# A change to a kernel

A Trainium2 kernel in raw Bass. Each change is traced through the code before it is run; then its result is given, and at the end why.

## The inputs

From the reference program:

~~~python
D_MODEL = 1024
BATCH = 1
SEQ = 512
DEPTH = 2
GRID_W = 64
CTX_LEN = 256
EPS = 1e-6
FOURIER_HEADS = 4
FOURIER_HEAD_DIM = D_MODEL // 8
FOURIER_WIDTH = FOURIER_HEADS * FOURIER_HEAD_DIM
HEAD_DIM = 64
N_Q_HEADS = (D_MODEL // 2) // HEAD_DIM
N_KV_HEADS = 2
GQA_GROUP = N_Q_HEADS // N_KV_HEADS
ATTN_WIDTH = N_Q_HEADS * HEAD_DIM
KV_WIDTH = N_KV_HEADS * HEAD_DIM
Q_END = FOURIER_WIDTH + ATTN_WIDTH
IN_WIDTH = Q_END + 2 * KV_WIDTH
MIX_WIDTH = FOURIER_WIDTH + ATTN_WIDTH
WINDOW = 128
BLOCK = 128
ROPE_THETA = 10000.0
POOL_WINDOWS = (2, 4, 8, 16)
POOL_GROUP = D_MODEL // len(POOL_WINDOWS)
FFN_HIDDEN = ((-(-8 * D_MODEL // 3)) + 255) // 256 * 256
N_EVEN = (DEPTH + 1) // 2
N_ODD = DEPTH // 2
DEPTH_2 = 1
MEM_LEN = 256
NSA_HEADS = 8
NSA_KV_HEADS = 2
NSA_GROUP = NSA_HEADS // NSA_KV_HEADS
SB_HEADS = 8
MIX_WIDTH_2 = (NSA_HEADS + SB_HEADS) * HEAD_DIM
CMP_LEN = 32
CMP_STRIDE = 16
CMP_HIDDEN = 256
SEL_BLOCK = 64
SEL_TOPK = 16
WINDOW_2 = 512
Q_BLOCK = 128
def setup_inputs(seed=0):
    out = dict(first_inputs(seed))
    for name, value in second_inputs(seed + 1).items():
        if name != "x":
            out[name + "_2"] = value
    return out
def setup_inputs(seed=0):
    import zlib
    import numpy as np
    out = dict(_drawn_inputs(seed))
    spreads = {}
    factors = {'ctx': 3.263,
     'norm_mix_g': 3.261,
     'attn_sink': 64.0,
     'nsa_q_norm_2': 8.0,
     'nsa_kc_norm_2': 8.0,
     'nsa_ks_norm_2': 8.0,
     'nsa_kw_norm_2': 8.0,
     'cmp_pos_k_2': 8.0,
     'cmp_pos_v_2': 3.285,
     'mem_x_norm_2': 8.0,
     'mem_kv_norm_2': 8.0,
     'mem_q_norm_2': 8.0,
     'mem_k_norm_2': 8.0,
     'ffn2_norm_2': 3.237}
    for name, (base, spread) in spreads.items():
        noise = np.random.default_rng([zlib.crc32(name.encode()), seed]).standard_normal(out[name].shape)
        drawn = base * np.exp(spread * noise) if base else spread * noise
        out[name] = __import__('jax').numpy.asarray(drawn.astype(out[name].dtype))
    for name, factor in factors.items():
        out[name] = (out[name] * factor).astype(out[name].dtype)
    return out
~~~

## The kernel

This version passes the check below. Parts that the changes do not touch are left out, as marked.

~~~python
from contextlib import ExitStack
import numpy as np
import concourse.bass as bass
from concourse import mybir
ALU = mybir.AluOpType
ACT = mybir.ActivationFunctionType
AXX = mybir.AxisListType.X
F32 = mybir.dt.float32
F32R = mybir.dt.float32r
BF16 = mybir.dt.bfloat16
I32 = mybir.dt.int32
P = 128
T = 512
NC = 8
# ... lines 15 to 18 left out
NCMP = 31
# ... lines 20 to 50 left out
    def up(self, *keys):
        return self._raise(1, keys)
# ... lines 53 to 56 left out
class Unit:
    def __init__(self, kind, src, tag):
        self.kind, self.src, self.tag = kind, src, tag
        self.kc, self.cols = src.shape[1], src.shape[2]
def weight_units(A):
    units = []
    def w_cols(tag, w, c0, cols, k0=0, kc=NC):
        units.append(Unit("w", w[k0 * P:(k0 + kc) * P, c0:c0 + cols].rearrange("(k p) n -> p k n", p=P), tag))
# ... lines 65 to 80 left out
    def ffn(f, w1, w3, w2, extra=()):
# ... lines 82 to 87 left out
        for g in range(4):
            for s, (k0, kc) in enumerate(((0, 8), (8, 7), (15, 7))):
                w_cols((f, 2, g, s), w2, g * 256, 256, k0, kc)
# ... lines 91 to 97 left out
    for n, c0 in enumerate((0, 256, 512)):
        w_cols(("q2", n), wi, c0, 256)
    cmp_ = [(("cmp", z, k), A[n][0], 0, 256, 8 * k) for z, n in enumerate(("cmp_w1_k_2", "cmp_w1_v_2")) for k in range(2)]
    for tag, c0, cols in (("ks", 768, 256), ("kw", 1024, 128), ("vw", 1152, 152), (("sq", 0), 1304, 256), (("sq", 1), 1560, 256),
                          (("sk", 0), 1816, 256), (("sk", 1), 2072, 256), (("sv", 0), 2328, 256), (("sv", 1), 2584, 256)):
        w_cols(tag, wi, c0, cols)
# ... lines 104 to 111 left out
class Job:
    def __init__(self, name, n, heads, width, at, scores, masks, values, group):
        self.name, self.n, self.par, self.heads, self.width, self.at = name, n, n % 2, heads, width, at
        self.scores, self.masks, self.values = scores, masks, values
        self.groups = [values[b:b + group] for b in range(0, len(values), group)]
# ... lines 117 to 120 left out
def program(nc, A, out, tables):
    ctx = ExitStack()
    with ctx:
        def signal(name):
            return Signal(ctx.enter_context(nc.semaphore(name)), tables.setdefault(name, {}))
        MM, ST, SC, PT, AO = (signal(n) for n in ("pe_product", "pe_statistic", "pe_scores", "pe_turned", "pe_attended"))
        WHI, AX, AE, EX, AF = (signal(n) for n in ("act_weight_hi", "act_split", "act_copied", "act_exp", "act_function"))
        WLO, VX, VE, VS, VA, VF = (signal(n) for n in ("dve_weight_lo", "dve_split", "dve_copied", "dve_softmax",
# ... lines 129 to 134 left out
        def sb(name, shape, dt=F32, stack=ctx):
            return stack.enter_context(nc.sbuf_tensor(name, shape, dt))
        def sbr(name, shape, dt=F32):
            return ctx.enter_context(nc.sbuf_tensor(name, shape, dt, side="right"))
        ps = ctx.enter_context(nc.psum_tensor("ps", [P, 8 * 512], F32))
        pb = [ps[:, i * 512:(i + 1) * 512] for i in range(8)]
        xh = sb("xh", [P, NC, T], F32R)
        xl = sb("xl", [P, NC, T], F32R)
# ... lines 143 to 166 left out
        part = ExitStack()
# ... lines 168 to 174 left out
        part = ExitStack()
# ... lines 176 to 201 left out
            part.close()
        second = ExitStack()
        w2c = acc[:, 0:512].rearrange("p (z c n) -> p z c n", z=2, c=2)
        b2c = acc[:, 512:1024]
        C2S2 = sb("C2S2", [P, 1280], F32, second)
        C2, S2 = C2S2[:, 0:T], C2S2[:, T:2 * T]
        q2 = sb("q2", [P, 4, T], F32, second)
        ksT = sb("ksT", [P, 2, T], F32, second)
        kwT = sb("kwT", [P, 2, T], F32, second)
        v2s = sb("v2s", [P, 4, 256], F32, second)
        v2w = sb("v2w", [P, 4, 256], F32, second)
        gts = sb("gts", [P, 4, 24], F32, second)
        qsT = sb("qsT", [P, 4, T], F32, second)
        ksbT = sb("ksbT", [P, 4, T], F32, second)
        vsb = sb("vsb", [P, 4, T], F32, second)
        kcC = sb("kcC", [P, 2 * NCMP], F32, second)
        vcC = sb("vcC", [32, 256], F32, second)
        hid = sb("hid", [P, 2, 2 * NCMP], F32, second)
        part = ExitStack()
        kcr = sb("kcr", [P, 2, T], F32, part)
        kb = sb("kb", [P, 16, 2 * NCMP], F32, part)
        kbh = sb("kbh", [P, 16, 2 * NCMP], F32R, part)
        kbl = sb("kbl", [P, 16, 2 * NCMP], F32R, part)
        rsm = sb("rsm", [P, T], F32, part)
        rcol = sb("rcol", [P, 4], F32, part)
        sel = sb("sel", [P, T], F32, part)
        hidt = sb("hidt", [P, 256], F32, part)
        part.close()
        part = ExitStack()
        pr2 = sb("pr2", [P, 2, 4, T], F32, part)
        pt2 = sb("pt2", [P, 2, 4 * T], F32, part)
        part.close()
        second.close()
        part = ExitStack()
        qm = sb("qm", [P, 2, T], F32, part)
        pr3 = sb("pr3", [P, 2, 4, LC], F32, part)
        pt3 = sb("pt3", [P, 2, 2 * T], F32, part)
# ... lines 239 to 260 left out
        of = {u.tag: i for i, u in enumerate(units) if u.kind == "w"}
# ... lines 262 to 264 left out
        before = {c: chunks[i - 1] for i, c in enumerate(chunks) if i}
# ... lines 266 to 269 left out
        def halves(u):
            s, n = place[u] % 2, units[u].kc * units[u].cols
            return [w[s][:, 0:n].rearrange("p (k n) -> p k n", k=units[u].kc) for w in (wh, wl)]
        at = {"act": 0, "dve": 0}
        def act_weights(e, u):
            while at["act"] < len(worder) and worder[at["act"]] <= u:
                k, i = at["act"], worder[at["act"]]
                n = units[i].kc * units[i].cols
# ... lines 278 to 282 left out
        def dve_units(e, u):
            while at["dve"] <= u:
# ... lines 285 to 287 left out
                if units[i].kind == "w":
                    n, s = units[i].kc * units[i].cols, place[i] % 2
                    e.wait_ge(*WHI[i])
                    e.tensor_tensor(wl[s][:, 0:n], r[:, 0:n], wh[s][:, 0:n].bitcast(F32), ALU.subtract).then_inc(*WLO.up(i))
                elif units[i].kind == "ada":
# ... lines 293 to 306 left out
        def dve_quarter(e, i, q):
            assert at["dve"] == i
            w = units[i].kc * units[i].cols // 4
# ... lines 310 to 312 left out
            if q == 3:
                m.then_inc(*WLO.up(i))
# ... lines 315 to 317 left out
        def act_ahead(e, u):
            act_weights(e, next_w(u) if next_w(u) - u <= 3 else u)
        def dve_ahead(e, u):
            dve_units(e, next_w(u) if next_w(u) - u <= 3 else u)
        def pe_modulation(e, layer, j, bank=7):
# ... lines 323 to 328 left out
        def dve_modulation(e, layer, j, bank=7):
# ... lines 330 to 343 left out
        def mm3(e, dst, ah, al, bh, bl, start, stop):
            e.matmul(dst, ah, bh, start=start, stop=False)
            e.matmul(dst, ah, bl, start=False, stop=False)
            return e.matmul(dst, al, bh, start=False, stop=stop)
        def split_ready(e, stage, k):
            e.wait_ge(*VX[stage, k])
        def pe_proj(e, bank, u, col, src_h, src_l, stage=None, nk=NC, k0=0, start=True, stop=True, n=T, kw=0):
            hi, lo = halves(u)
            for k in range(nk):
                if stage is not None:
                    split_ready(e, stage, k0 + k)
                m = mm3(e, pb[bank][:, 0:n], hi[:, kw + k, col:col + P], lo[:, kw + k, col:col + P], src_h[:, k0 + k, 0:n],
                        src_l[:, k0 + k, 0:n], start and k == 0, stop and k == nk - 1)
            return m
        def pe_proj2(e, banks, u, src_h, src_l, stage, keys):
            hi, lo = halves(u)
            for k in range(NC):
                e.wait_ge(*AX[stage, k])
                for cc in range(2):
                    for w in (hi, lo):
                        e.matmul(pb[banks[cc]], w[:, k, cc * P:(cc + 1) * P], src_h[:, k, :], start=k == 0 and w is hi, stop=False)
                split_ready(e, stage, k)
                for cc in range(2):
# ... lines 367 to 377 stand in the diff
            nb, ind = (n + P - 1) // P, cst[:, 256:384:64] if heads == 2 else k_("one")
            for b in range(nb):
                w, o = min(P, n - b * P), at + b * heads
                m = e.matmul(pb[7][0:w, o:o + heads], src[:, b * P:b * P + w], ind, start=True, stop=True)
            m.then_inc(*ST.up(("sums", key)))
        def act_root(e, key, i, heads, n, mean, at=0):
            nb = (n + P - 1) // P
            w = P if nb > 1 else n
            e.wait_ge(*ST["sums", key])
            e.activation(hs[0:w, i, 0:nb * heads], pb[7][0:w, at:at + nb * heads], ACT.Sqrt,
                         bias=cst[0:w, CST["eps"]:CST["eps"] + 1], scale=1.0 / mean).then_inc(*AF.up(("root", key)))
# ... lines 389 to 411 left out
        def pe_spread(e, key, i, heads, n, bank, o=0):
# ... lines 413 to 420 left out
        def act_squares(e, key, src, n, ready, tmp_free, ssum_free):
            e.wait_ge(*ready)
            for c in range(NC):
# ... lines 424 to 427 left out
                else:
                    if c > 2:
                        e.wait_ge(*VF["square", key, c - 2])
                    elif tmp_free:
# ... lines 432 to 439 left out
        def act_norm(e, key, dh, n, shift):
            for c in range(NC):
# ... lines 442 to 444 left out
                else:
                    m = e.activation(dh[:, c, 0:n], tmp[c % 3][:, 0:n], ACT.Identity, bias=shift(c))
# ... lines 447 to 470 left out
        def dve_head_scaled(e, key, src, gain, n, bank=6):
# ... lines 472 to 474 left out
        def pe_head_spread(e, key, i, n, bank=6):
# ... lines 476 to 479 left out
        def dve_rope(e, key, i, src, cos, sin, scale, n=T, bank=5):
            e.wait_ge(*ST["rot", key])
            e.scalar_tensor_tensor(out=tmp[i][:, 0:n], in0=pb[bank][:, 0:n], scalar=scale, in1=sin, op0=ALU.mult,
                                   op1=ALU.mult).then_inc(*VF.up(("rotated", key)))
            e.scalar_tensor_tensor(out=src, in0=src, scalar=scale, in1=cos, op0=ALU.mult, op1=ALU.mult).then_inc(
                *VF.up(("rope a", key)))
            e.wait_ge(*VF["rope a", key])
            e.tensor_tensor(src, src, tmp[i][:, 0:n], ALU.add).then_inc(*VF.up(("rope", key)))
# ... lines 488 to 491 left out
        def turned(J, k):
            return (VE if k % 2 else AE)[J.name, "turn", k]
# ... lines 494 to 586 left out
        def dve_turn(e, J, banks=(4, 5, 7)):
            for i, (k, src, dst) in enumerate(turn_parts(J, 1, banks)):
# ... lines 589 to 591 left out
                e.tensor_copy(dst, src).then_inc(*VE.up((J.name, "turn", k)))
        def pe_attend(e, J):
            i = 0
            for k, group in score_groups(J):
                e.wait_ge(*turned(J, k))
                for col, w, v in group:
                    turned_ = pts[J.name][0:w, J.par, i * J.heads * P:(i + 1) * J.heads * P]
                    for o in range(2):
                        m = e.matmul(pb[6][o * 64:(o + 1) * 64, 0:J.heads * 64], v[:, o * 64:(o + 1) * 64],
                                     turned_.rearrange("p (a o q) -> p o a q", o=2, q=P)[:, o],
                                     start=J.first and i == 0, stop=J.last and i == len(J.values) - 1)
# ... lines 603 to 626 left out
        def act_split_x(e, key, c, gain, dh=xh):
            e.activation(dh[:, c, :], xT[:, c, :], ACT.Identity, scale=gain).then_inc(*AX.up((key, c)))
        def dve_split_x(e, key, c, gain, dh=xh, dl=xl):
# ... lines 630 to 632 left out
        def sp_unit(e, i):
            u = units[i]
            if i > 1:
                if units[i - 2].kind == "w":
                    e.wait_ge(*WLO[i - 2])
                else:
                    e.wait_ge(*VA[i - 2])
            dst = raw[i % 2][:, 0:u.kc * u.cols].rearrange("p (k n) -> p k n", k=u.kc)
# ... lines 641 to 670 left out
        def act_prologue(e):
# ... lines 672 to 688 left out
            for tb in range(2):
                e.wait_ge(*MM["vm", tb])
                e.copy(vm[:, tb, :], pb[2 - 2 * tb][:, 0:256]).then_inc(*AE.up(("vm", tb)))
# ... lines 692 to 698 left out
            act_norm(e, "x", xh, T, lambda c: ada[0][:, c:c + 1])
# ... lines 700 to 708 left out
        def dve_prologue(e):
# ... lines 710 to 729 left out
            dve_norm(e, "x", xT, T, lambda c: cf[:, c:c + 1], lambda c: ada[0][:, c:c + 1], xh, xl, 5)
# ... lines 731 to 756 left out
        def pe_prologue(e):
# ... lines 758 to 765 left out
            e.wait_ge(*WLO[0])
            pe_proj(e, 0, 0, 0, mh, ml, "mem", n=LC).then_inc(*MM.up(("km", 0)))
            pe_proj(e, 1, 0, P, mh, ml, n=LC).then_inc(*MM.up(("km", 1), ("w", 0)))
            e.wait_ge(*WLO[1])
            pe_proj_tok(e, 2, 1, 0, 256, mh, ml, 0).then_inc(*MM.up(("vm", 0)))
# ... lines 771 to 775 left out
            pe_proj_tok(e, 0, 1, 0, 256, mh, ml, 1).then_inc(*MM.up(("vm", 1), ("w", 1)))
# ... lines 777 to 796 left out
        def pe_mix_in(e):
            for n in range(4):
                u = of["in", n]
                e.wait_ge(*WLO[u])
                if n == 0:
                    pe_proj2(e, (0, 1), u, xh, xl, "x", [("in", 0), ("in", 1)])
                    continue
                for cc in range(2):
# ... lines 805 to 811 left out
                    pe_proj(e, c % 4, u, cc * P, xh, xl).then_inc(*MM.up(("in", c), *([("w", u)] if cc else [])))
# ... lines 813 to 820 left out
            e.wait_ge(*WLO[u])
            pe_proj(e, 0, u, 0, xh, xl).then_inc(*MM.up(("in", "k")))
# ... lines 823 to 825 left out
            pe_proj(e, 1, u, 0, mh, ml, "ctx", n=LC).then_inc(*MM.up(("in", "kc")))
# ... lines 827 to 829 left out
            pe_proj(e, 3, u, P, xh, xl).then_inc(*MM.up(("in", "v")))
            pe_proj(e, 4, u, P, mh, ml, n=LC).then_inc(*MM.up(("in", "vc"), ("w", u)))
        def act_mix_in(e):
            for n in range(4):
                u = of["in", n]
                if n:
                    act_ahead(e, u)
# ... lines 837 to 844 left out
            for key, dst, src in (("k", kT[:, :], pb[0]), ("kc", kcT[:, :], pb[1][:, 0:LC]),
# ... lines 846 to 869 left out
        def pool_mix_in(e):
            e.wait_ge(*VF["rope", "k"])
            e.dma_start(kTs[0:64], kT[64:128]).then_inc(*LAND["kTs"].landed("low"))
            e.dma_start(kTs[64:128], kT[0:64]).then_inc(*LAND["kTs"].landed("kTs"))
            e.wait_ge(*AE["in", "kc"])
            e.dma_start(kcTs[0:64], kcT[64:128]).then_inc(*LAND["kcTs"].landed("low"))
            e.dma_start(kcTs[64:128], kcT[0:64]).then_inc(*LAND["kcTs"].landed("kcTs"))
        def act_values(e, key, src, n, dst):
            full = dst.rearrange("p t (j a d) -> p (t j) a d", j=2, a=2)
            e.wait_ge(*ST["turned", key])
            e.copy(full, src[:, 0:n].rearrange("p (t d) -> p t d", d=64).unsqueeze(2).broadcast_to([P, n // 64, 2, 64])).then_inc(
                *AE.up(("values", key)))
# ... lines 882 to 885 left out
        def pe_over_dims(e, c):
            if c % 2 == 0:
                e.wait_ge(*VF["folded", c // 2])
            for tb in range(4):
                if c == 0 and tb == 0:
                    e.wait_ge(*VF["rotated", "k"])
                elif c or tb > 1:
                    p = (c, tb - 2) if tb > 1 else (c - 1, tb + 2)
                    e.wait_ge(*(AE if tb % 2 else VE)["dims", *p])
# ... lines 895 to 900 left out
                m.then_inc(*ST.up(("dims", c, tb)))
        MIX_BANK = (4, 7)
        def pe_fourier(e):
# ... lines 904 to 908 left out
            for c in range(4):
                if c < 3:
                    pe_over_dims(e, c + 1)
                if c == 1:
                    e.wait_ge(*AE["in", "kc"])
# ... lines 914 to 916 left out
                if c == 3:
                    e.wait_ge(*LAND["kTs"]["kTs"])
                    e.wait_ge(*LAND["kcTs"]["kcTs"])
                    e.wait_ge(*AE["values", "vc"])
                    e.wait_ge(*VA["m", 0, 2])
                    pe_scores(e, first_[0])
                for tb in range(4):
                    e.wait_ge(*(AE if tb % 2 else VE)["dims", c, tb])
# ... lines 925 to 928 left out
        def act_over_dims(e, c):
            for tb in (1, 3):
                e.wait_ge(*ST["dims", c, tb])
                if c > 1 and tb == 1:
                    e.wait_ge(*MM["fourier", c - 2])
                e.copy(ab[c % 2][:, tb, :], pb[5 + tb % 2][:, 0:256]).then_inc(*AE.up(("dims", c, tb)))
# ... lines 935 to 943 left out
        def dve_over_dims(e, c):
            for tb in (0, 2):
                e.wait_ge(*ST["dims", c, tb])
                if c > 1 and tb == 0:
                    e.wait_ge(*MM["fourier", c - 2])
                e.tensor_copy(ab[c % 2][:, tb, :], pb[5 + tb % 2][:, 0:256]).then_inc(*VE.up(("dims", c, tb)))
# ... lines 950 to 962 left out
        def first_jobs():
            jobs, k = [], 0
            for i in range(4):
                nb = [b for b in (i - 1, i, i + 1) if 0 <= b < 4]
                m = len(nb)
                for j in range(2):
                    for h2 in range(2):
                        def scores(g, i=i, j=j, h2=h2, nb=nb, m=m):
                            h = 4 * j + 2 * h2 + g
                            r = slice((h % 2) * 64, (h % 2) * 64 + 64)
                            kk, kc = (kT, kcT) if h % 2 == j else (kTs, kcTs)
# ... lines 974 to 977 left out
                        values = [(n * P, P, vt[:, b, j * P:(j + 1) * P]) for n, b in enumerate(nb)] + \
# ... lines 979 to 986 left out
        def pe_first_attention(e):
# ... lines 988 to 1007 left out
            e.wait_ge(*WLO[of["out", 0]])
# ... lines 1009 to 1028 left out
        def dve_first_attention(e):
            n = len(first_)
            for s in range(n + 2):
# ... lines 1032 to 1037 left out
                if s > 1:
                    J = first_[s - 2]
                    for g in range(2):
                        r = slice(g * 64, g * 64 + 64)
                        cols = slice(J.i * P, (J.i + 1) * P)
# ... lines 1043 to 1053 left out
        def pe_mix_out(e, name, stage):
            for n in range(4):
                u = of[name, n]
                e.wait_ge(*WLO[u])
                for cc in range(2):
# ... lines 1059 to 1062 left out
                    pe_proj(e, c % 2, u, cc * P, xh, xl, stage if c == 0 else None, NC - k0, k0, k0 == 0, kw=k0).then_inc(
# ... lines 1064 to 1113 left out
        def pe_first_gates(e, f):
            stage = NORMED[f][0]
            u = of[f, 1, 0]
            hi, lo = halves(u)
            e.wait_ge(*WLO[u])
# ... lines 1119 to 1144 left out
        def act_shifted(e, f):
            e.wait_ge(*MM["shifted", f])
            if f == 2:
                e.wait_ge(*VE["pool", 3])
# ... lines 1149 to 1154 left out
        def pe_ffn(e, f, stage):
            for g in range(NF // 2):
                u = of[f, 1, g]
                e.wait_ge(*WLO[u])
                if g == 0 and f < 3:
                    pe_first_gates(e, f)
                elif g == 0:
                    e.wait_ge(*VF[2 if f == 3 else "mo", "residual", 5])
                    pe_proj2(e, (0, 1), u, xh, xl, stage, [(f, 0), (f, 1)])
# ... lines 1164 to 1168 left out
                else:
                    for cc in range(2):
                        i = 2 * g + cc
                        e.wait_ge(*gate_read(f, i - 2))
                        pe_proj(e, cc, u, cc * P, xh, xl).then_inc(*MM.up((f, i), *([("w", u)] if cc else [])))
                pe_finish(e, u)
                u = of[f, 3, g]
                e.wait_ge(*WLO[u])
                for cc in range(2):
# ... lines 1178 to 1180 left out
                    elif f < 3:
                        e.wait_ge(*VF["shifted", f])
                    pe_proj(e, 2 + cc, u, cc * P, xh, xl, stage if f < 3 and i == 0 else None).then_inc(*MM.up((f, "up", i), *([("w", u)] if cc else [])))
# ... lines 1184 to 1189 left out
            for g in range(4):
                for s, (k0, kc) in enumerate(((0, 8), (8, 7), (15, 7))):
                    u = of[f, 2, g, s]
                    e.wait_ge(*WLO[u])
                    for cc in range(2):
                        c, b = 2 * g + cc, 2 * (g % 2) + cc
                        if s == 0:
                            if g == 0:
                                e.wait_ge(*gate_read(f, NF - 2 + cc))
                            elif g == 1:
# ... lines 1200 to 1202 left out
                        m = pe_proj(e, b, u, cc * P, *hidden[f], f if g == 0 and cc == 0 else None, kc, k0, k0 == 0,
                                    k0 + kc == NF)
# ... lines 1205 to 1210 left out
        def act_gate(e, f, i):
# ... lines 1212 to 1215 left out
            elif f < 3:
# ... lines 1217 to 1223 left out
        def act_ffn(e, f, each):
            for g in range(NF // 2):
                act_ahead(e, of[f, 1, g])
# ... lines 1227 to 1233 left out
                act_ahead(e, of[f, 3, g])
# ... lines 1235 to 1240 left out
            for g in range(4):
                for s in range(3):
                    act_ahead(e, of[f, 2, g, s])
# ... lines 1244 to 1294 left out
                    e.tensor_tensor(t, pb[2 + cc], t, ALU.mult).then_inc(*VF.up(("up", f, i)))
# ... lines 1296 to 1339 left out
        def pe_pool_shift(e, hi, lo):
            for g in range(4):
                for k in range(2):
                    sh, sl = (s[:, 2 * g + k:2 * g + k + 1].broadcast_to([P, P]) for s in (shift_h, shift_l))
                    m = mm3(e, pb[4 + g // 2][:, (g % 2) * 256:(g % 2 + 1) * 256], sh, sl, hi[:, 2 * g + k, :], lo[:, 2 * g + k, :],
# ... lines 1345 to 1347 left out
        def pe_pool_mixed(e, g, hi, lo):
            for k in range(2):
                split_ready(e, "gained", 2 * g + k)
            for b in range(4):
                for k in range(2):
                    s = slice(b * P, (b + 1) * P)
                    m = mm3(e, pb[ZB[g][b // 2]][:, (b % 2) * 256:(b % 2 + 1) * 256], xh[:, 2 * g + k, s], xl[:, 2 * g + k, s],
                            hi[:, 2 * g + k, :], lo[:, 2 * g + k, :], k == 0, k == 1)
            m.then_inc(*MM.up(("pool", "mixed", g), *([("w", of["pool"])] if g == 3 else [])))
        def pe_pool_windows(e, g):
            e.wait_ge(*VE["pool", g])
# ... lines 1359 to 1366 left out
        def pe_pool(e):
            u = of["pool"]
            hi, lo = halves(u)
            e.wait_ge(*WLO[u])
            e.wait_ge(*VX["shift"])
            pe_pool_shift(e, hi, lo)
# ... lines 1373 to 1375 left out
            pe_pool_mixed(e, 0, hi, lo)
            pe_pool_mixed(e, 1, hi, lo)
            e.wait_ge(*AE["pool", "shift", 0])
            pe_pool_mixed(e, 2, hi, lo)
# ... lines 1380 to 1382 left out
            pe_pool_mixed(e, 3, hi, lo)
# ... lines 1384 to 1393 left out
        def act_pool(e):
# ... lines 1395 to 1398 left out
            act_ahead(e, of["pool"])
# ... lines 1400 to 1403 left out
            act_ahead(e, of[2, 1, 0])
        def dve_pool(e):
            def put(g):
# ... lines 1407 to 1412 left out
                m.then_inc(*VE.up(("pool", g)))
# ... lines 1414 to 1439 left out
        def act_both(e, c):
# ... lines 1441 to 1444 left out
            e.activation(dst, xT[:, c, :], ACT.Square, scale=v_("fin", c)).then_inc(*AF.up(("ss2", c)))
# ... lines 1446 to 1459 left out
        def act_both_root(e):
            h, h2 = hs[:, 2, 0:4], hs[:, 2, 4:8]
            e.wait_ge(*ST["both sums"])
            e.activation(h, pb[7][:, 0:4], ACT.Sqrt, bias=k_("eps"), scale=1.0 / D).then_inc(*AF.up("root first"))
            e.wait_ge(*VF["second mean"])
            e.activation(h2, h2, ACT.Sqrt, bias=k_("eps")).then_inc(*AF.up("root second"))
        def dve_both_inverse(e):
# ... lines 1467 to 1470 left out
            e.scalar_tensor_tensor(out=h2, in0=pb[7][:, 4:8], scalar=1.0 / D, in1=h, op0=ALU.mult, op1=ALU.mult).then_inc(
                *VF.up("second half mean"))
            e.wait_ge(*VF["second half mean"])
            e.tensor_tensor(h2, h2, h, ALU.mult).then_inc(*VF.up("second mean"))
            e.wait_ge(*AF["root second"])
            e.reciprocal(h2, h2).then_inc(*VF.up("inverse second"))
            e.wait_ge(*VF["inverse second"])
            e.tensor_tensor(h2, h2, h, ALU.mult).then_inc(*VF.up("inverse both"))
        def pe_both_spread(e):
            e.wait_ge(*VF["inverse both"])
            pe_spread(e, "second", 2, 1, T, 6, o=4)
            pe_spread(e, "first", 2, 1, T, 5)
        def dve_both_spread(e):
            e.wait_ge(*ST["spread", "second"])
# ... lines 1485 to 1497 left out
        def pe_cmp(e, z, k):
            u = of["cmp", z, k]
            hi, lo = halves(u)
            e.wait_ge(*WLO[u])
            if k == 0:
                e.wait_ge(*VX["blocks", z])
            for kk in range(8):
                m = mm3(e, pb[3][0:2 * NCMP, 0:256], kbh[:, 8 * k + kk, :], kbl[:, 8 * k + kk, :], hi[:, kk, :], lo[:, kk, :],
                        k == 0 and kk == 0, k == 1 and kk == 7)
            m.then_inc(*MM.up(("w", u), *([("cmp", z)] if k else [])))
        def pe_cmp_turn(e, z):
# ... lines 1509 to 1512 left out
            m.then_inc(*ST.up(("turned", "hid", z)))
        def pe_w_in(e):
            u = of["q2", 0]
            e.wait_ge(*WLO[u])
            e.wait_ge(*VF[3, "residual", 5])
            pe_proj2(e, (0, 1), u, xh, xl, "n4", [("in2", "q0"), ("in2", "q1")])
# ... lines 1519 to 1521 left out
            e.wait_ge(*WLO[u])
            pe_proj(e, 2, u, 0, xh, xl).then_inc(*MM.up(("in2", "q2")))
            pe_head_sums(e, "q0", 0, 8, VF["token term", 3])
            pe_head_sums(e, "q1", 1, 16, VF["token term", 3])
            pe_proj(e, 3, u, P, xh, xl).then_inc(*MM.up(("in2", "q3"), ("w", u)))
# ... lines 1527 to 1536 left out
            e.wait_ge(*WLO[u])
            e.wait_ge(*AE["raw", "q0"])
            pe_proj(e, 0, u, 0, xh, xl).then_inc(*MM.up(("in2", "kc raw")))
# ... lines 1540 to 1545 left out
            pe_proj(e, 1, u, P, xh, xl).then_inc(*MM.up(("in2", "vc raw"), ("w", u)))
# ... lines 1547 to 1554 left out
            e.wait_ge(*WLO[u])
            e.wait_ge(*VF["compressed", 0])
            pe_proj(e, 0, u, 0, xh, xl).then_inc(*MM.up(("in2", "ks")))
            pe_rope2(e, "q2", q2[:, 2, :], bank=5)
            pe_rope2(e, "q3", q2[:, 3, :], bank=7)
            pe_proj(e, 2, u, P, xh, xl).then_inc(*MM.up(("in2", "vs"), ("w", u)))
# ... lines 1561 to 1563 left out
            e.wait_ge(*VE["scaled", "vs"])
# ... lines 1565 to 1567 left out
            e.wait_ge(*WLO[u])
            e.wait_ge(*VF["compressed", 1])
            pe_proj(e, 1, u, 0, xh, xl).then_inc(*MM.up(("in2", "kw"), ("w", u)))
# ... lines 1571 to 1573 left out
            u = of["vw"]
            e.wait_ge(*WLO[u])
            pe_proj(e, 2, u, 0, xh, xl).then_inc(*MM.up(("in2", "vw")))
# ... lines 1577 to 1579 left out
            hi, lo = halves(u)
            for k in range(NC):
                m = mm3(e, pb[0][0:24, :], hi[:, k, P:P + 24], lo[:, k, P:P + 24], xh[:, k, :], xl[:, k, :], k == 0, k == NC - 1)
            m.then_inc(*MM.up(("in2", "gates"), ("w", u)))
            e.wait_ge(*AE["raw", "kw"])
            e.wait_ge(*AE["hid", 0])
            e.wait_ge(*LAND["w2c"]["w2c"])
            for f in range(2):
                m = e.matmul(pb[1][:, 0:2 * NCMP], w2c[:, 0, f, :], hid[:, f, :], start=f == 0, stop=f == 1)
            m.then_inc(*MM.up(("in2", "kc")))
            e.wait_ge(*VE["scaled", "vw"])
            e.wait_ge(*AE["values", "vs"])
            pe_values(e, "vw", tmp[0], T, 4)
# ... lines 1593 to 1596 left out
            for s, name in enumerate(("sq", "sk")):
                for y in range(2):
                    u = of[name, y]
                    e.wait_ge(*WLO[u])
                    for cc in range(2):
                        c = 2 * y + cc
                        if name == "sq" and c == 0:
                            e.wait_ge(*VE["scaled", "gates"])
                        elif name == "sq" and c == 1:
                            e.wait_ge(*AE["kc"])
                        elif c > 1:
                            e.wait_ge(*VE[name, c - 2])
                        else:
                            e.wait_ge(*VE["sq", 2 + c])
                        pe_proj(e, cc, u, cc * P, xh, xl).then_inc(*MM.up(("in2", name, c), *([("w", u)] if cc else [])))
                        if name == "sq" and c == 0:
                            pe_head_sums(e, "kc", 0, 0, VF["mean", "kw"], n)
                        elif name == "sq" and c == 1:
# ... lines 1615 to 1618 left out
                            pe_head_spread(e, "kc", 3, n)
                        elif name == "sq" and c == 2:
                            pe_cmp_turn(e, 1)
                            e.wait_ge(*VF["rotated", "kw"])
                            for j in range(2):
                                pe_rope2(e, ("kc", j), kcC[:, j * NCMP:(j + 1) * NCMP], NCMP, "kc", 5 + 2 * j)
                    if name == "sq" and y == 0:
                        pe_cmp(e, 1, 1)
                    elif name == "sq":
                        e.wait_ge(*AE["hid", 1])
                        for j in range(2):
                            for f in range(2):
# ... lines 1631 to 1648 stand in the diff
                e.wait_ge(*MM["cmp", 0])
            e.copy(kbh[:, :, :], kb[:, :, :]).then_inc(*AX.up(("blocks", z)))
        def act_gelu(e, z):
            e.wait_ge(*MM["cmp", z])
            e.activation(hidt[0:2 * NCMP, :], pb[3][0:2 * NCMP, 0:256], ACT.Gelu_apprx_tanh).then_inc(*AF.up(("gelu", z)))
        def act_hid(e, z):
            e.wait_ge(*ST["turned", "hid", z])
            if z:
                e.wait_ge(*MM["in2", "kc"])
            e.copy(hid[:, :, :], pb[3][:, 0:128].rearrange("p (f n) -> p f n", f=2)[:, :, 0:2 * NCMP]).then_inc(
                *AE.up(("hid", z)))
        def act_w_in(e):
            n = 2 * NCMP
            act_ahead(e, of["q2", 0])
# ... lines 1663 to 1665 left out
            act_ahead(e, of["q2", 1])
# ... lines 1667 to 1674 left out
            act_ahead(e, of["q2", 2])
            act_head_root(e, "q3", 4)
            act_blocks(e, 0)
            act_ahead(e, of["ks"])
            act_head_in(e, "ks", 0, ksT[:, 0, :], 0)
            act_head_root(e, "ks", 1)
            act_ahead(e, of["cmp", 0, 0])
            act_values(e, "vs", pb[4], T, v2s)
            act_ahead(e, of["kw"])
            act_head_in(e, "kw", 1, kwT[:, 0, :], 1)
            act_ahead(e, of["cmp", 0, 1])
# ... lines 1686 to 1688 left out
            act_ahead(e, of["vw"])
            act_hid(e, 0)
            e.wait_ge(*MM["in2", "kc"])
            e.copy(kcC[:, :], pb[1][:, 0:n]).then_inc(*AE.up("kc"))
            e.wait_ge(*AE["kc"])
            e.wait_ge(*ST["turned", "vw"])
            e.activation(tmp[0][:, 0:n], kcC[:, :], ACT.Square).then_inc(*AF.up(("square", "kc")))
            act_ahead(e, of["cmp", 1, 0])
            act_values(e, "vw", pb[4], T, v2w)
            act_ahead(e, of["sq", 0])
            act_root(e, "kc", 3, 2, n, 64)
            e.wait_ge(*ST["turned", "gates"])
            e.activation(gts[:, :, :], pb[2][:, 0:96].rearrange("p (a b) -> p a b", a=4), ACT.Sigmoid).then_inc(*AF.up("sigmoid"))
            act_ahead(e, of["cmp", 1, 1])
            act_gelu(e, 1)
            act_ahead(e, of["sq", 1])
            act_hid(e, 1)
            e.wait_ge(*MM["in2", "vc"])
# ... lines 1707 to 1718 stand in the diff
                m.then_inc(*VF.up(("angle", count[0])))
                count[0] += 1
            def last():
                e.wait_ge(*VF["angle", count[0] - 1])
            pi = float(np.float32(3.1415925))
            e.wait_ge(*LAND["pos"]["pos"])
            step(e.tensor_copy(ang, posi))
            last()
            step(e.tensor_scalar(ang, ang, cst[rows33, CST["freq"]:CST["freq"] + 1], None, ALU.mult))
# ... lines 1728 to 1765 left out
        def dve_stick_in(e, name, c):
            e.wait_ge(*MM["in2", name, c])
            if name == "sq":
                e.scalar_tensor_tensor(out=qsT[:, c, :], in0=pb[c % 2], scalar=0.125, in1=rsm[:, :], op0=ALU.mult,
                                       op1=ALU.mult).then_inc(*VE.up((name, c)))
            else:
                e.tensor_tensor(ksbT[:, c, :], pb[c % 2], rsm[:, :], ALU.mult).then_inc(*VE.up((name, c)))
        def dve_scaled(e, key, dst, src, factor, free):
            e.wait_ge(*MM["in2", key])
            e.wait_ge(*free)
            e.tensor_tensor(dst, src, factor, ALU.mult).then_inc(*VE.up(("scaled", key)))
        def dve_w_in(e):
# ... lines 1778 to 1783 left out
            e.tensor_copy(rcol[:, :], hs[:, 0, 0:4]).then_inc(*VF.up("root columns"))
# ... lines 1785 to 1795 left out
            dve_compressed(e, 0, "kc raw")
# ... lines 1797 to 1823 left out
            dve_ahead(e, of["vw"])
            dve_scaled(e, "vw", tmp[0][:, :], pb[2], rsm[:, :], ST["sums", "ks"])
# ... lines 1826 to 1830 left out
            dve_inverse(e, "kc", 3, 2, n)
            dve_stick_in(e, "sq", 0)
            dve_head_scaled(e, "kc", kcC[:, :], v_("gkc"), n)
# ... lines 1834 to 1836 left out
            for j in range(2):
                dve_rope(e, ("kc", j), 2 + j, kcC[:, j * NCMP:(j + 1) * NCMP], C2[:, 31:T:16], S2[:, 31:T:16], 1.0, NCMP, 5 + 2 * j)
            dve_stick_in(e, "sq", 2)
            dve_stick_in(e, "sq", 3)
            for y in range(2):
                dve_ahead(e, of["sk", y])
                dve_stick_in(e, "sk", 2 * y)
                dve_stick_in(e, "sk", 2 * y + 1)
            dve_ahead(e, of["sv", 0])
            dve_ahead(e, of["sv", 1])
# ... lines 1847 to 1853 left out
        def pool_w_in(e):
# ... lines 1855 to 1862 left out
            for key, dst in (("ks", ksT), ("kw", kwT)):
                e.wait_ge(*VF["rope", key])
                e.dma_start(dst[0:64, 1, :], dst[64:128, 0, :]).then_inc(*LAND[key + "T"].landed("low"))
                e.dma_start(dst[64:128, 1, :], dst[0:64, 0, :]).then_inc(*LAND[key + "T"].landed(key + "T"))
        def nsa_jobs():
            jobs, k = [], 0
            for i in range(4):
                for j in range(2):
                    for br in range(3):
# ... lines 1872 to 1879 left out
                        if br:
                            v, masks = v2s if br == 1 else v2w, [(i * P, P, b_("diag"))]
                            values = [(b * P, P, v[:, b, j * P:(j + 1) * P]) for b in range(i + 1)]
                        else:
                            values, masks = [(0, NCMP, vcC[0:NCMP, j * P:(j + 1) * P])], [(0, NCMP, b_("cmp", NCMP, 32 * i))]
                        J = Job("nsa", len(jobs), 4, (i + 1) * P if br else NCMP, lambda g: g * 512, scores, masks, values, 1)
# ... lines 1886 to 1911 left out
        def pe_stick_scores(e, n):
# ... lines 1913 to 1915 left out
            elif n == 2:
# ... lines 1917 to 1938 left out
        def act_stick_logs(e, n):
            e.wait_ge(*EX["abs", n])
            e.activation(ze[n % 2], ze[n % 2], ACT.Exp, scale=-1.0).then_inc(*EX.up(("small", n)))
# ... lines 1942 to 1987 left out
        def pe_stick_attend(e, n):
# ... lines 1989 to 1991 left out
            elif n == 1:
# ... lines 1993 to 1995 left out
            for x, (c, i, o) in enumerate(stick_entries(n)):
                for b in range(i + 1):
                    for y in range(2):
                        r, a = slice(y * 64, y * 64 + 64), y * 512 + o + b * P
                        m = e.matmul(pb[6 + n % 2][r, x * P:(x + 1) * P], vsb[:, b, c * P + y * 64:c * P + y * 64 + 64],
# ... lines 2001 to 2011 left out
        def act_stick_put(e, n):
            dst, src = stick_places(n, xh)
            e.wait_ge(*AO["stick", n])
            act_put(e, dst, src, ("stick", n))
        def dve_stick_put(e, n):
            dst, src = stick_places(n, xl)
            e.wait_ge(*AX["stick", n])
            dve_put(e, dst, src, stick_places(n, xh)[0], ("stick", n), *([("mix2", c) for c in range(NC)] if n == NU - 1 else []))
        def nsa_places(J, o):
            r = slice(o * 64, o * 64 + 64)
            return (r, slice(2 * J.j, 2 * J.j + 2), slice(J.i * P, (J.i + 1) * P),
                    pb[6][r, 0:256].rearrange("p (a q) -> p a q", q=P))
# ... lines 2024 to 2041 stand in the diff
                        e.wait_ge(*VX["nsa", J.n - 1, 1])
                    pe_attend(e, J)
                elif n >= 3:
                    pe_stick_attend(e, n - 3)
        def act_second_attention(e):
            for s in range(NN + NU + 4):
                n = s - NN
                if s < NN:
                    act_exp(e, nsa_[s])
                elif n < NU:
                    if n == 0:
                        e.preload_act_table_set("natural_log_exp_and_others")
                    act_stick_abs(e, n)
                if 2 <= n < NU + 2:
                    act_stick_exp(e, n - 2)
                if 0 <= n < NU:
# ... lines 2058 to 2063 stand in the diff
                        e.wait_ge(*AO["nsa", J.n])
                        for o in range(2):
                            r, cs, cols, src = nsa_places(J, o)
                            act_put(e, xh[r, cs, cols], src, ("nsa", J.n, o))
                elif n >= 4:
                    act_stick_put(e, n - 4)
        def dve_second_attention(e):
            for s in range(NN + NU + 4):
                n = s - NN
                if s < NN:
                    dve_max(e, nsa_[s])
                elif n < NU:
# ... lines 2076 to 2080 left out
                if 1 < s < NN + 2:
                    J = nsa_[s - 2]
                    if J.last:
                        for o in range(2):
                            r, cs, cols, src = nsa_places(J, o)
                            e.wait_ge(*AX["nsa", J.n, o])
                            dve_put(e, xl[r, cs, cols], src, xh[r, cs, cols], ("nsa", J.n, o))
                elif n >= 4:
# ... lines 2089 to 2104 left out
        def pe_memory(e):
            u = of["mq"]
            e.wait_ge(*WLO[u])
# ... lines 2108 to 2136 left out
            e.wait_ge(*WLO[u])
# ... lines 2138 to 2145 left out
        def act_memory(e):
            act_head_in(e, "qm0", 2, qm[:, 0, :], 0)
            act_head_root(e, "qm0", 1)
            act_ahead(e, of["mq"])
            act_head_in(e, "qm1", 3, qm[:, 1, :], 1)
            act_head_root(e, "qm1", 2)
            for s in range(6):
# ... lines 2153 to 2156 left out
                if s > 1:
                    for c in range(2):
                        e.wait_ge(*AO["mem", s - 2, c])
                        for o in range(2):
                            r, cols, src = mem_places(mem_[s - 2], c, o)
                            act_put(e, oh[r, c, cols], src, ("mem", s - 2, c, o))
            act_ahead(e, of["mo"])
# ... lines 2164 to 2172 left out
        def dve_memory(e):
# ... lines 2174 to 2184 left out
            for s in range(6):
# ... lines 2186 to 2191 left out
                if s > 1:
                    for c in range(2):
                        for o in range(2):
                            r, cols, src = mem_places(mem_[s - 2], c, o)
                            e.wait_ge(*AX["mem", s - 2, c, o])
                            dve_put(e, ol[r, c, cols], src, oh[r, c, cols], ("mem", s - 2, c, o),
# ... lines 2198 to 2227 left out
        def _(e):
# ... lines 2229 to 2233 left out
            act_ahead(e, of[1, 1, 0])
# ... lines 2235 to 2237 left out
            act_norm(e, "out", xh, T, lambda c: ada[0][:, 24 + c:25 + c])
# ... lines 2239 to 2244 left out
            act_norm(e, "pool", xh, T, lambda c: ada[1][:, 24 + c:25 + c])
# ... lines 2246 to 2258 left out
        def _(e):
# ... lines 2260 to 2267 left out
            dve_norm(e, "out", xT, T, lambda c: cf[:, 16 + c:17 + c], lambda c: ada[0][:, 24 + c:25 + c], xh, xl, 6)
# ... lines 2269 to 2274 left out
            dve_norm(e, "pool", xT, T, lambda c: cf[:, 32 + c:33 + c], lambda c: ada[1][:, 24 + c:25 + c], xh, xl, 6)
# ... lines 2276 to 2412 left out
~~~

## The check

Each version is built for the chip and then run in the instruction-level simulator with its race detector on. The run must end, and the outputs must be finite and agree with the reference within bounds. A version can fail by a data race, a semaphore race, a deadlock, NaN or inf, wrong values, a read of memory that it has not written, or a refusal by the build. The simulator fills memory that was never written with NaN and refuses most reads of bytes that still belong to an earlier tile.

## Change 1, to the kernel above

~~~diff
--- before.py
+++ after.py
@@ -367,11 +367,11 @@
                     m = e.matmul(pb[banks[cc]], hi[:, k, cc * P:(cc + 1) * P], src_l[:, k, :], start=False, stop=k == NC - 1)
                     if k == NC - 1:
                         m.then_inc(*MM.up(keys[cc], *([("w", u)] if cc else [])))
-        def pe_proj_tok(e, bank, u, c0, cols, src_h, src_l, tb):
+        def pe_proj_tok(e, bank, u, c0, cols, src_h, src_l, tb, o=0):
             hi, lo = halves(u)
             s = slice(tb * P, (tb + 1) * P)
             for k in range(NC):
-                m = mm3(e, pb[bank][:, 0:cols], src_h[:, k, s], src_l[:, k, s], hi[:, k, c0:c0 + cols], lo[:, k, c0:c0 + cols],
+                m = mm3(e, pb[bank][:, o:o + cols], src_h[:, k, s], src_l[:, k, s], hi[:, k, c0:c0 + cols], lo[:, k, c0:c0 + cols],
                         k == 0, k == NC - 1)
             return m
         def pe_sums(e, key, src, heads, n, at=0):
@@ -1631,18 +1631,28 @@
                                 m = e.matmul(pb[6][0:NCMP, j * P:(j + 1) * P], hid[:, f, j * NCMP:(j + 1) * NCMP],
                                              w2c[:, 1, f, :], start=f == 0, stop=f == 1)
                         m.then_inc(*MM.up(("in2", "vc")))
-            for y in range(2):
-                u = of["sv", y]
-                e.wait_ge(*WLO[u])
-                for tb in range(4):
-                    if tb == 3:
-                        e.wait_ge(*AE["sv", (y, 0)])
-                    elif y:
-                        e.wait_ge(*AE["sv", (0, 3 if tb == 0 else tb)])
-                    else:
-                        e.wait_ge(*(AF["sigmoid"], AE["hid", 1], AE["values", "vw"])[tb])
-                    pe_proj_tok(e, 2 + tb % 3, u, 0, 256, xh, xl, tb).then_inc(
-                        *MM.up(("sv", y, tb), *([("w", u)] if tb == 3 else [])))
+            u = of["sv", 0]
+            e.wait_ge(*WLO[u])
+            for tb in range(4):
+                e.wait_ge(*(AF["sigmoid"], AE["hid", 1], AE["values", "vw"], AE["sv", (0, 0)])[tb])
+                pe_proj_tok(e, 2 + tb % 3, u, 0, 256, xh, xl, tb).then_inc(
+                    *MM.up(("sv", 0, tb), *([("w", u)] if tb == 3 else [])))
+            u = of["sv", 1]
+            e.wait_ge(*WLO[u])
+            e.wait_ge(*VF["rope", ("kc", 1)])
+            pe_late_values(e, 0)
+        LATE = [(7, 0), (7, 256), (6, 0), (7, 0)]
+        def late_values(tb):
+            bank, o = LATE[tb]
+            return pb[bank][:, o:o + 256]
+        def pe_late_values(e, tb):
+            bank, o = LATE[tb]
+            pe_proj_tok(e, bank, of["sv", 1], 0, 256, xh, xl, tb, o).then_inc(
+                *MM.up(("sv", 1, tb), *([("w", of["sv", 1])] if tb == 3 else [])))
+        def act_late_values(e, tb):
+            e.wait_ge(*MM["sv", 1, tb])
+            e.activation(vsb[:, tb, 256:512], late_values(tb), ACT.Identity, scale=rcol[:, tb:tb + 1]).then_inc(
+                *AE.up(("sv", (1, tb))))
         def act_blocks(e, z):
             e.wait_ge(*VF["blocks", z])
             if z:
@@ -1707,12 +1717,13 @@
             e.copy(vcC[0:NCMP, :], pb[6][0:NCMP, 0:256]).then_inc(*AE.up("vc"))
             act_ahead(e, of["sk", 0])
             act_ahead(e, of["sk", 1])
-            for y in range(2):
-                act_ahead(e, of["sv", y])
-                for tb in range(4):
-                    e.wait_ge(*MM["sv", y, tb])
-                    e.activation(vsb[:, tb, y * 256:(y + 1) * 256], pb[2 + tb % 3][:, 0:256], ACT.Identity,
-                                 scale=rcol[:, tb:tb + 1]).then_inc(*AE.up(("sv", (y, tb))))
+            act_ahead(e, of["sv", 0])
+            for tb in range(4):
+                e.wait_ge(*MM["sv", 0, tb])
+                e.activation(vsb[:, tb, 0:256], pb[2 + tb % 3][:, 0:256], ACT.Identity,
+                             scale=rcol[:, tb:tb + 1]).then_inc(*AE.up(("sv", (0, tb))))
+            act_ahead(e, of["sv", 1])
+            act_late_values(e, 0)
         def dve_angles(e):
             count = [0]
             def step(m):
@@ -2024,18 +2035,28 @@
         def pe_second_attention(e):
             e.wait_ge(*LAND["ksT"]["ksT"])
             e.wait_ge(*LAND["kwT"]["kwT"])
-            e.wait_ge(*VF["rope", ("kc", 1)])
-            e.wait_ge(*AE["sv", (1, 3)])
+            e.wait_ge(*VE["sk", 3])
+            e.wait_ge(*AE["sv", (0, 3)])
             for s in range(NN + NU + 3):
                 n = s - NN
                 if s < NN:
                     pe_scores(e, nsa_[s])
                 elif n < NU:
                     pe_stick_scores(e, n)
+                if s == 0:
+                    pe_late_values(e, 1)
+                if s == 3:
+                    e.wait_ge(*AE["sv", (1, 3)])
                 if 0 < s <= NN:
                     pe_turn(e, nsa_[s - 1])
                 elif 2 <= n < NU + 2:
                     pe_stick_sums(e, n - 2)
+                if s == 1:
+                    pe_late_values(e, 2)
+                if s == 2:
+                    e.wait_ge(*AE["sv", (1, 0)])
+                    pe_late_values(e, 3)
+                    e.wait_ge(*AE["sv", (1, 2)])
                 if 1 < s < NN + 2:
                     J = nsa_[s - 2]
                     if J.first and J.n:
@@ -2058,6 +2079,8 @@
                     act_stick_logs(e, n)
                 if 0 < s <= NN:
                     act_turn(e, nsa_[s - 1])
+                if s < 3:
+                    act_late_values(e, 1 + s)
                 if 1 < s < NN + 2:
                     J = nsa_[s - 2]
                     if J.last:
~~~

### Trace

1. The diff, in order.
 - `pe_proj_tok` gains `o=0`, so its output is `pb[bank][:, o:o + cols]`.
 - End of `pe_w_in`: unit `sv 0` keeps its four products. Unit `sv 1` now issues only block 0, after `VF["rope", ("kc", 1)]`.
 - `LATE` places blocks 0 to 3 at bank 7 columns 0, bank 7 columns 256, bank 6 columns 0 and bank 7 columns 0. `act_late_values` reads them, with scale `rcol[:, tb:tb + 1]`, into `vsb[:, tb, 256:512]`.
 - End of `act_w_in`: the `sv 0` blocks, then late block 0.
 - `pe_second_attention`: the entry waits become `VE["sk", 3]` and `AE["sv", (0, 3)]`. Late blocks 1, 2 and 3 are issued at s = 0, 1 and 2, with some waits.
 - `act_second_attention`: late block 1 + s is read at s = 0, 1, 2, after `act_turn`.

2. `o`: the other callers pass no `o`, so their output is unchanged. Bank 7 with `o=256` covers columns 256 to 511, inside one 2 KiB bank. Operands keep their dtypes and memories. This closes.

3. `sv 0`: the old y = 0 branch waited `AF["sigmoid"]`, `AE["hid", 1]`, `AE["values", "vw"]`, and for tb = 3 `AE["sv", (0, 0)]`. The new tuple holds the same four, with banks 2, 3, 4, 2. It closes.

4. Removed entry waits. `VF["rope", ("kc", 1)]` moved to just before late block 0 on the same PE queue, so it still precedes the scores. `AE["sv", (1, 3)]` was replaced by `AE["sv", (0, 3)]` at entry, and itself moved to s = 3. The old wait therefore also put every ACT read of `sv 1` before any attention work. What depended on that is examined in steps 6 to 8.

5. Can late block 0 land on a live bank 7? The last rope there is `5 + 2 * j` with j = 1, which is bank 7, and its reader is `dve_rope`. `VF["rope", ("kc", 1)]` follows that read. The kc sums in bank 7 feed the root, inverse and spread before that rope. This closes.

6. Late block 1 against the read of block 0. PE: block 0 ends with `MM ("sv", 1, 0)`. Then come the LAND waits, `VE["sk", 3]`, `AE["sv", (0, 3)]`, `pe_scores(nsa_[0])`, and at s = 0 `pe_late_values(e, 1)`, with 24 matmuls into bank 7 columns 256 to 511 on all 128 partitions. ACT: `act_late_values(e, 0)` waits for `MM["sv", 1, 0]` and reads bank 7 columns 0 to 255 on 128 partitions. Does a wait put that read before block 1?
 - `AE["sv", (0, 3)]` is raised by an earlier ACT instruction, so it does not cover the read.
 - `AE["sv", (1, 0)]` is first waited at s = 2.
 - The body of `pe_scores` is left out. The next ACT work, `act_exp(nsa_[0])`, itself needs those scores, so no later ACT signal can be required by them.
 - No printed wait orders the pair. The bytes differ but the bank and quadrants are the same. The Trainium skill's PSUM page says a TensorE write and a ScalarE read on one bank and quadrant at once raise `PSUM_COLLISION`, disjoint columns included.
 An unordered bank conflict stands.

7. The other late PSUM places.
 - Block 2, bank 6: the previous readers are the kc head scaling, before the rope, and the `vcC` copy, which ACT runs before `AE["sv", (0, 3)]`. `AE["sv", (1, 2)]` precedes the first `pe_attend` in bank 6. Closed.
 - Block 3, bank 7 columns 0: `AE["sv", (1, 0)]` covers block 0. The block 1 read sits on ACT at s = 0, before the exp of job 1, on whose result `pe_turn(nsa_[1])` at s = 2 has to depend, although its wait is left out.
 - Turn banks are (4, 5, 7). The i = 0 jobs have one group each, so bank 7 would fall to job 2, at s = 3, after `AE["sv", (1, 3)]`. `turn_parts` is left out, but this fits.

8. Who owns `rcol` during attention? It is allocated in `part` with `kcr, kb, kbh, kbl, rsm, rcol, sel, hidt`. That stack is closed, and `pr2` and `pt2` are allocated in the next `part` from the same base.
 - Bytes per partition from the base: `kcr` 0 to 4096, `kb` to 8064, `kbh` to 12032, `kbl` to 16000, `rsm` to 18048, `rcol` 18048 to 18064.
 - `pr2` is 2 × 4 × 512 × 4 = 16384, so `pt2` is 16384 to 32768. Its parity-0 slot is 16384 to 24576. `rcol` is elements 416 to 419 of that slot.
 - Job 0 has parity 0, four heads and one value of width 31. Per `pe_attend` its turned tile is `pts[J.name][0:w, J.par, 0:512]`, on partitions 0 to 30. That range contains elements 416 to 419, taking `pts["nsa"]` as `pt2`.
 - By `turned`, k = 0 is even, so ACT writes it, in `act_turn(nsa_[0])` at s = 1.

9. Next on ACT at s = 1 is `act_late_values(e, 2)`, which reads `rcol[:, 2:3]`. It waits only for `MM["sv", 1, 2]`. PE issues that product after `pe_turn(nsa_[0])` but without waiting for job 0's `AE` turn signal. So the turn write and the scale read overlap in bytes with no semaphore between them. The Vector page of the Trainium skill reports a ScalarE accumulator output read stale as the next op's `scale` without a semaphore. The passing code itself puts `e.wait_ge(*AE["kc"])` between ACT's write and read of `kcC`. Even in order, on rows 0 to 30 the bytes that blocks 2 and 3 read as their scale would hold attention weights instead of the root. So this place carries a second fault.

10. Could it hang? ACT s = 0 needs late 1, issued after scores 0. At s = 1 its turn precedes late 2 on both engines. At s = 2 PE waits for `AE["sv", (1, 0)]` and, after issuing late 3, `AE["sv", (1, 2)]`, both raised by earlier ACT work. At s = 3 `AE["sv", (1, 3)]` comes from ACT s = 2, after late 3. No cycle shows. The weight release `("w", of["sv", 1])` comes at block 3, before `act_mix_out` needs the slot.

11. Weighing. The earliest fault is the bank 7 pair at s = 0, a PE write against an ACT read with no ordering, which a race detector meets on any schedule. At s = 1 comes the unsynchronised write of `pt2` against the read of `rcol`. Forecast: the run should be stopped for a data race, bank 7 first, with wrong values as the lesser alternative.

Verdict before the run: it fails with a data race (chance of passing: 4 in 100).

### Result

The version failed with a data race.

~~~text
PsumBankConflict: PSUM bank conflict (core 0): Activation READ(ps) and the earlier PE WRITE(ps) both use PSUM bank 7, partitions 0-31, and nothing orders them: the earlier instruction is PE instruction #7008 and engine Activation is only synchronized with PE instructions through #6992.
Prior Instruction I-13723 :  PE Matmult out=[dt.float32@ps_set+3840:[[4096, 128], [1, 256]]] in=[dt.float32r@wl1_set+512:[[2048, 128], [1, 256]], dt.float32r@xh_set+1152:[[4096, 128], [1, 128]]] start_tensor_calc=False stop_tensor_calc=False tile_size=(128, 128) tile_position=(0, 0) 
Current Instruction I-2090 : ACT Activation wait:S[pe_product]>=274 out=[dt.float32@vsb_set+256:[[2048, 128], [1, 256]]] in=[dt.float32@ps_set+3584:[[4096, 128], [1, 256]], 0, dt.float32@rcol_set:[[4, 128], [1, 1]], 0] func=ActivationFunctionType.Identity  update:S[act_copied]++1
~~~

## Trying a fix

Step 6 found it: PE #7008 is late block 1, writing from `ps` column 3840 (bank 7, 256), while I-2090 reads block 0 at 3584. PE must wait for `AE["sv", (1, 0)]`; block 3 needs `(1, 1)` likewise. Steps 8 and 9's overwritten `rcol` needs bytes outside `pt2`.

~~~diff
--- before.py
+++ after.py
@@ -224,5 +224,4 @@
         kbl = sb("kbl", [P, 16, 2 * NCMP], F32R, part)
         rsm = sb("rsm", [P, T], F32, part)
-        rcol = sb("rcol", [P, 4], F32, part)
         sel = sb("sel", [P, T], F32, part)
         hidt = sb("hidt", [P, 256], F32, part)
@@ -231,4 +230,5 @@
         pr2 = sb("pr2", [P, 2, 4, T], F32, part)
         pt2 = sb("pt2", [P, 2, 4 * T], F32, part)
+        rcol = sb("rcol", [P, 4], F32, part)
         part.close()
         second.close()
@@ -2045,4 +2045,5 @@
                     pe_stick_scores(e, n)
                 if s == 0:
+                    e.wait_ge(*AE["sv", (1, 0)])
                     pe_late_values(e, 1)
                 if s == 3:
@@ -2055,5 +2056,5 @@
                     pe_late_values(e, 2)
                 if s == 2:
-                    e.wait_ge(*AE["sv", (1, 0)])
+                    e.wait_ge(*AE["sv", (1, 1)])
                     pe_late_values(e, 3)
                     e.wait_ge(*AE["sv", (1, 2)])
~~~

Both bank 7 reads now precede the next write there. ACT raises `(1, 0)` before attention and `(1, 1)` at s = 0, so no cycle appears. `rcol` sits beyond `pt2`, so `act_turn` cannot overwrite it before blocks 2 and 3. The second phase's peak grows by 16 bytes, while `sel` and `hidt` move down. The SBUF total, neighbours in left-out phases and the left-out turn banks are the remaining risks; passing is likely. Chance of passing: 84 in 100.

The patched version passed the check.

The pass confirms that bank 7's reads and writes are ordered; the patched version was not run on a chip. The patch cures the bank fault. No run tested the `rcol` move or `AE["sv", (1, 1)]` alone. That wait may repeat an order that `pe_turn`, left out, likely gives, so "needs" is unproven. The change stays otherwise whole.

## Why change 1 failed

The rule that decides the case is on the Trainium skill's PSUM page: a PE write and a ScalarE read of one bank and quadrant need an order between them, and disjoint columns do not excuse them. Before the change, `e.wait_ge(*AE["sv", (1, 3)])` stood ahead of the attention loop and covered every such read of `sv 1`. A chip is at risk too: colliding reads mostly get wrong data when the two overlap in time.

The trace in hindsight. The forecast was right, and step 6 decided it: it named the very pair in the message. Step 7 leaned on left-out bodies (`turn_parts`, the wait in `pe_turn`), and step 6 could not see `pe_scores`; the message settles that nothing in it orders the pair. The second fault of steps 8 and 9 was never reported by a run: the check stopped first, and the step's byte count assumes contiguous allocation. The patched version does not have it, because `rcol` is now allocated after `pt2` in the same `part`, so the two share no bytes.

To carry over. When PSUM products are moved past a wait that used to cover all their reads, list for each bank and quadrant the last access by each other engine before each new write, and require that the write be ordered after it, by a wait on it or through other waits, even where the columns differ.
